# A change to a kernel

A Trainium2 kernel in Tile. Each change is traced through the code before it is run; then its result is given, and at the end why.

## The inputs

From the reference program:

~~~python
D_MODEL = 1024
BATCH = 1
SEQ = 512
DEPTH = 2
DEC_BATCH = 8
DEC_SEQ = 1
PAST_LEN = 2048
PAGE_SIZE = 128
N_A_LAYERS = DEPTH // 2
N_B_LAYERS = DEPTH - N_A_LAYERS
HEAD_DIM = 64
N_HEADS = D_MODEL // HEAD_DIM
N_KV_HEADS = 4
GROUP = N_HEADS // N_KV_HEADS
ROT_DIM = HEAD_DIM // 4
ROPE_THETA = 500000.0
WINDOW = 128
BLOCK = 128
CONV_WIDTH = 3
FFN_HIDDEN = -(-8 * D_MODEL // (3 * 256)) * 256
PLE_DIM = 256
RMS_EPS = 1e-6
NEG_INF = -1e30
kernel_name = "yoco_shortconv_swa_sink_decoder_step"
_drawn_inputs = setup_inputs
def setup_inputs(seed: int = 0) -> dict:
    key = jax.random.key(seed)
    ks = iter(jax.random.split(key, 40))
    f32 = jnp.float32
    def nrm(shape, scale):
        return jax.random.normal(next(ks), shape, f32) * scale
    w_buf = min(WINDOW, PAST_LEN)
    qw = N_HEADS * HEAD_DIM
    kvw = N_KV_HEADS * HEAD_DIM
    return {
        "x_prompt": nrm((BATCH, SEQ, D_MODEL), 1.0),
        "x_sample": nrm((DEC_BATCH, DEC_SEQ, D_MODEL), 1.0),
        "state_conv": nrm((N_A_LAYERS, DEC_BATCH, CONV_WIDTH - 1, D_MODEL), 1.0),
        "cache_k_win": nrm((DEC_BATCH, w_buf, N_KV_HEADS, HEAD_DIM), 1.0),
        "cache_v_win": nrm((DEC_BATCH, w_buf, N_KV_HEADS, HEAD_DIM), 1.0),
        "p_prompt": nrm((DEPTH, BATCH, SEQ, PLE_DIM), 1.0),
        "p_sample": nrm((DEPTH, DEC_BATCH, DEC_SEQ, PLE_DIM), 1.0),
        "norm_mix_g": 1.0 + nrm((DEPTH, D_MODEL), 0.02),
        "norm_ffn_g": 1.0 + nrm((DEPTH, D_MODEL), 0.02),
        "norm_ple_g": 1.0 + nrm((DEPTH, D_MODEL), 0.02),
        "kv_norm_g": 1.0 + nrm((D_MODEL,), 0.02),
        "final_norm_g": 1.0 + nrm((D_MODEL,), 0.02),
        "conv_w_in": nrm((N_A_LAYERS, D_MODEL, 3 * D_MODEL), D_MODEL ** -0.5),
        "conv_w": nrm((N_A_LAYERS, CONV_WIDTH, D_MODEL), CONV_WIDTH ** -0.5),
        "conv_w_out": nrm((N_A_LAYERS, D_MODEL, D_MODEL), D_MODEL ** -0.5),
        "w_k": nrm((D_MODEL, kvw), D_MODEL ** -0.5),
        "w_v": nrm((D_MODEL, kvw), D_MODEL ** -0.5),
        "w_q": nrm((N_B_LAYERS, D_MODEL, qw), D_MODEL ** -0.5),
        "sinks": nrm((N_B_LAYERS, N_HEADS), 0.5),
        "w_o": nrm((N_B_LAYERS, qw, D_MODEL), qw ** -0.5),
        "ffn_w_gate": nrm((DEPTH, D_MODEL, FFN_HIDDEN), D_MODEL ** -0.5),
        "ffn_w_up": nrm((DEPTH, D_MODEL, FFN_HIDDEN), D_MODEL ** -0.5),
        "ffn_w_down": nrm((DEPTH, FFN_HIDDEN, D_MODEL), FFN_HIDDEN ** -0.5),
        "ple_w_proj": nrm((DEPTH, PLE_DIM, D_MODEL), PLE_DIM ** -0.5),
        "ple_w_gate": nrm((DEPTH, D_MODEL, D_MODEL), D_MODEL ** -0.5),
    }
def setup_inputs(seed=0):
    import zlib
    import numpy as np
    out = dict(_drawn_inputs(seed))
    spreads = {}
    factors = {'norm_ffn_g': 3.933,
     'norm_ple_g': 64.0,
     'kv_norm_g': 8.374,
     'final_norm_g': 7.779,
     'sinks': 24.807}
    for name, (base, spread) in spreads.items():
        noise = np.random.default_rng([zlib.crc32(name.encode()), seed]).standard_normal(out[name].shape)
        drawn = base * np.exp(spread * noise) if base else spread * noise
        out[name] = __import__('jax').numpy.asarray(drawn.astype(out[name].dtype))
    for name, factor in factors.items():
        out[name] = (out[name] * factor).astype(out[name].dtype)
    return out
~~~

## The kernel

This version passes the check below. Lines that stand in the diff are not repeated here, as marked.

~~~python
from contextlib import ExitStack
import numpy as np
import concourse.bacc as bacc
import concourse.bass as bass
import concourse.tile as tile
from concourse import mybir
from concourse.bass_utils import run_bass_kernel_spmd
# ... lines 8 to 13 stand in the diff
D = 1024
S = 512
NB = 8
T = S + NB
TH = T // 2
KD = D // 128
FF = 2816
MF = FF // 128
PLE = 256
KP = PLE // 128
HD = 64
NH = 16
NKV = 4
GR = NH // NKV
WIN = 128
PAST = 2048
ROT = 16
# ... lines 31 to 39 stand in the diff
        sp = ctx.enter_context(tc.tile_pool(name="small", bufs=4))
        wr = ctx.enter_context(tc.tile_pool(name="wraw", bufs=3))
        wp = ctx.enter_context(tc.tile_pool(name="wpair", bufs=4))
        pp = ctx.enter_context(tc.tile_pool(name="ps2", bufs=1, space=bass.MemoryType.PSUM))
        pq = ctx.enter_context(tc.tile_pool(name="ps1", bufs=1, space=bass.MemoryType.PSUM))
# ... lines 45 to 51 stand in the diff
        banks = {"tags": "ABC", "i": 0}
        def ps2(name):
            tags = banks["tags"]
            banks["i"] += 1
            return pp.tile([128, 2, 512], F32, tag=tags[banks["i"] % len(tags)], name=name)
        def ps1(name, shape=None):
# ... lines 58 to 74 stand in the diff
        DTAGS = ["E2", "E3", "E4", "E5", "E0", "E1"] + [f"D{i}" for i in range(3, 11)]
        def dpairs(n, first, name):
            out, i = [], first
            while len(out) < n:
                tag = DTAGS[i]
                i += 1
                w = 1 if tag[0] == "E" else 2
                t = slot(tag, [128, w, 2, T], F32R, f"{name}{tag}")
                out += [(t[:, q, 0, :], t[:, q, 1, :]) for q in range(w)]
            return out[:n]
        def split_to(pair, src):
            A.copy(pair[0], src)
            V.tensor_tensor(pair[1], src, pair[0].bitcast(F32), ALU.subtract)
        def prep(pair, n, k):
            A.mul(pair[0], h[k], gain(n, k))
            V.scalar_tensor_tensor(pair[1], h[k], gain(n, k), pair[0].bitcast(F32), ALU.mult, ALU.subtract)
        def wsplit(w, name, step=8, dst=None):
            kt = w.shape[1]
            res = []
            for k0 in range(0, kt, step):
                n = min(step, kt - k0)
                raw = wr.tile([128, 8, 128], F32, tag="raw", name=f"{name}r{k0}")
                nc.sync.dma_start(raw[:, :n], w[:, k0:k0 + n, :])
                for q0 in range(0, n, 4):
                    q = min(4, n - q0)
                    if dst is None:
                        pr = wp.tile([128, 2, 4, 128], F32R, tag="pair", name=f"{name}p{k0 + q0}")
                    else:
                        pr = dst[:, :, k0 + q0:k0 + q0 + q]
                    A.copy(pr[:, 0, :q], raw[:, q0:q0 + q])
                    V.tensor_tensor(pr[:, 1, :q], raw[:, q0:q0 + q], pr[:, 0, :q].bitcast(F32), ALU.subtract)
                    res += [(pr[:, 0, i, :], pr[:, 1, i, :]) for i in range(q)]
            return res
        def dense(w, xs, name, mid=None, ws=None):
            ps = ps2(name)
# ... lines 110 to 116 stand in the diff
                    for c in range(2):
                        TE.matmul(ps[:, c, :TH], l, r[:, c * TH:(c + 1) * TH],
                                  start=(k == 0 and i == 0), stop=(k == n - 1 and i == 2))
            return ps[:, :, :TH]
# ... lines 121 to 136 stand in the diff
                    A.activation(acc, x, AF.Square)
                else:
                    sq = temp(f"sq{self.name}{k}")[:, :self.w]
# ... lines 140 to 176 stand in the diff
        def after(m, norm, nids, pairs):
            norm.add(m)
# ... lines 179 to 191 stand in the diff
        convw = const("convw", [128, 3, KD])
        cstate = const("cstate", [128, KD, 2, NB])
        tabc = const("tabc", [128, T])
        tabs = const("tabs", [128, T])
# ... lines 196 to 216 stand in the diff
            V.scalar_tensor_tensor(c[:, 1:S], u[:, 0:S - 1], w[1], c[:, 1:S], ALU.mult, ALU.add)
            V.scalar_tensor_tensor(c[:, 2:S], u[:, 0:S - 2], w[0], c[:, 2:S], ALU.mult, ALU.add)
            V.scalar_tensor_tensor(c[:, S:], cstate[:, j, 1, :], w[1], c[:, S:], ALU.mult, ALU.add)
            V.scalar_tensor_tensor(c[:, S:], cstate[:, j, 0, :], w[0], c[:, S:], ALU.mult, ALU.add)
# ... lines 221 to 227 stand in the diff
            dp = slot("DP", [128, KP, 2, T], F32R, f"p{i}")
            pe = [(dp[:, q, 0, :], dp[:, q, 1, :]) for q in range(KP)]
            hid = dpairs(MF, 0, f"hid{i}")
            for m in range(MF):
                pg = dense(a["w_gate"][i, m], fx, f"g{i}{m}", nf.finish if m == 0 else None)
                t = temp(f"tg{i}{m}")
                V.tensor_tensor(halves(t), pg, halves(nf.r), ALU.mult)
                A.activation(t, t, AF.Silu)
                pu = dense(a["w_up"][i, m], fx, f"u{i}{m}")
                u = temp(f"tu{i}{m}")
                V.tensor_tensor(halves(u), pu, halves(nf.r), ALU.mult)
                V.tensor_tensor(u, t, u, ALU.mult)
                split_to(hid[m], u)
            for q in range(KP):
                pt = temp(f"pt{i}{q}")
                nc.sync.dma_start(pt, a["pT"][i, :, q, :])
                split_to(pe[q], pt)
            px = [xpair(k, f"px{i}{k}") for k in range(KD)]
            nq = Norm(f"q{i}")
            for m in range(KD):
                pd = dense(a["w_down"][i, m], hid, f"d{i}{m}")
                resid(m, pd, nq, ((N_PLE0, N_PLE1)[i],), (px,))
            return px, pe, nq
        fx = [xpair(k, f"fx0{k}") for k in range(KD)]
        nf = Norm("f0")
        for m in range(KD):
            po = dense(a["w_out"][m], yx, f"po{m}")
            resid(m, po, nf, (N_FFN0,), (fx,))
# ... lines 256 to 265 stand in the diff
            V.tensor_tensor(h[m], h[m], t, ALU.add)
            after(m, nk, (N_KV, N_MIX1), (kx, mx))
        dp = slot("DP", [128, 2, T], F32, "rope")
        cr, sr = dp[:, 0, :], dp[:, 1, :]
        shuf = list(range(8, 16)) + list(range(0, 8)) + list(range(16, 32))
        ksm = cp.tile([128, 2, NB], F32, tag="ksm", name="ksm")
        vsm = cp.tile([128, 2, NB], F32, tag="vsm", name="vsm")
        qsm = cp.tile([128, 8, NB], F32, tag="qsm", name="qsm")
# ... lines 274 to 293 stand in the diff
            pk = dense(a["w_k"][p], kx, f"k{p}", nk.finish if p == 0 else None)
            if p == 0:
                r = nk.r
                V.tensor_tensor(cr, tabc, r, ALU.mult)
                V.tensor_tensor(sr, tabs, r, ALU.mult)
            t = rope(pk, f"k{p}", cp.tile([128, T], F32, tag="k32", name="k32") if p else None)
            nc.sync.dma_start(o["kw"][:, p, :], t[:, S - WIN:])
            G.tensor_copy(ksm[:, p, :], t[:, S:])
            kt32.append(t)
        vt = []
        for p in range(2):
            pv = dense(a["w_v"][p], kx, f"v{p}")
            t = cp.tile([128, T], F32, tag="r2", name="vt1") if p else temp("vt0")
            V.tensor_tensor(halves(t), pv, halves(r), ALU.mult)
            nc.sync.dma_start(o["vw"][:, p, :], t[:, S - WIN:])
            G.tensor_copy(vsm[:, p, :], t[:, S:])
            vt.append(t)
# ... lines 311 to 317 stand in the diff
            V.tensor_tensor(vv[:, 1, :, 0::2, :], ps, vv[:, 0, :, 0::2, :].bitcast(F32), ALU.subtract)
            return vv.rearrange("p x n e d -> p x n (e d)")
        vv0 = vsplit(0, "D9")
        kk0 = ksplit(0, "D8", kt32[0])
        qx = [None] * 8
        def qtile(t_):
# ... lines 324 to 335 stand in the diff
            w = nk_ * 128
            nm_ = f"{p}{n}{e}"
            ps = pp.tile([128, 4, 256], F32, tag="C", name=f"s{nm_}")
            for j in range(4):
                for i in range(2):
                    TE.matmul(ps[:, j, :w], qx[4 * p + j][:, e, n * 128:(n + 1) * 128], kt[:, e, i, kc],
                              start=(i == 0), stop=(i == 1))
            P = slot(f"E{e}", [128, 4, 256], F32, f"P{nm_}")
            mxs = sp.tile([128, 4], F32, tag="mxs", name=f"mxs{nm_}")
            for j in range(4):
                V.tensor_tensor_reduce(P[:, j, :w], ps[:, j, :w], mask[:, 256 - w:], 1.0, -3e38,
                                       ALU.add, ALU.max, mxs[:, j:j + 1])
            sk = sinkb[:, 8 * p + 4 * e:8 * p + 4 * e + 4]
            V.tensor_tensor(mxs, mxs, sk, ALU.max)
            nmx = sp.tile([128, 4], F32, tag="nmx", name=f"nmx{nm_}")
            V.tensor_scalar(nmx, mxs, -1.0, None, ALU.mult)
            es = sp.tile([128, 4], F32, tag="es", name=f"es{nm_}")
            V.tensor_tensor(es, sk, mxs, ALU.subtract)
            A.activation(es, es, AF.Exp)
            sm = sp.tile([128, 4], F32, tag="sm", name=f"sm{nm_}")
            for j in range(4):
                A.activation(P[:, j, :w], P[:, j, :w], AF.Exp, bias=nmx[:, j:j + 1], accum_out=sm[:, j:j + 1])
# ... lines 358 to 364 stand in the diff
                for j in range(4):
                    TE.transpose(pt[:, j * 128:(j + 1) * 128], P[:, j, c * 128:(c + 1) * 128], ident)
                A.copy(PT[0][:, c], pt)
                V.tensor_tensor(PT[1][:, c], pt, PT[0][:, c].bitcast(F32), ALU.subtract)
            for c in range(nk_):
                b = n - nk_ + 1 + c
                for i, (x, y) in enumerate(((0, 0), (0, 1), (1, 0))):
                    TE.matmul(po, vv[:, x, b, e * HD:e * HD + 128], PT[y][:, c],
                              start=(e == 0 and c == 0 and i == 0), stop=(e == 1 and c == nk_ - 1 and i == 2))
        def attn(p, kt, vv, oh, ol):
            for n in range(4):
                po = pq.tile([128, 512], F32, tag="o", bufs=1, name=f"av{p}{n}")
                for e in range(2):
                    unit(p, n, e, kt, vv, po)
                po = po.rearrange("p (j c) -> p j c", j=4)
                c = slice(n * 128, (n + 1) * 128)
                A.copy(oh[:, :, c], po)
                V.tensor_tensor(ol[:, :, c], po, oh[:, :, c].bitcast(F32), ALU.subtract)
        def otiles(p, th, tl):
            return slot(th, [128, 4, T], F32R, f"oh{p}"), slot(tl, [128, 4, T], F32R, f"ol{p}")
        for t_ in range(4):
            qtile(t_)
        banks["tags"] = "AB"
        o0 = otiles(0, "D3", "D10")
        attn(0, kk0, vv0, *o0)
        for t_ in range(4, 8):
            qtile(t_)
        kk1 = ksplit(1, "D4", kt32[1])
        vv1 = vsplit(1, "D5")
        ks = slot("D6", [128, 2, NB, WIN + 2], F32, "ks")
        for p in range(2):
            nc.sync.dma_start(ks[:, p, :, :WIN], a["kc"][:, p, :, :])
            G.tensor_copy(ks[:, p, :, WIN], ksm[:, p, :])
        vc = slot("D7", [128, NB, 256], F32, "vc")
        nc.sync.dma_start(vc, a["vc"])
# ... lines 400 to 406 stand in the diff
            for j in range(4):
                for e in range(2):
                    rows = slice(e * HD, (e + 1) * HD)
                    c0 = 8 * p + 4 * e + j
                    G.tensor_copy(qe[rows, c0:c0 + 7 * 144 + 1:144], qsm[rows, 4 * p + j, :])
            for b in range(NB):
                TE.matmul(psx[:, :WIN + 1], qe[:, b * 128:(b + 1) * 128], ks[:, p, b, :WIN + 1],
                          start=(p == 0 and b == 0), stop=(p == 1 and b == NB - 1))
        mxs = sp.tile([128, 1], F32, tag="smx", name="smx")
        V.tensor_reduce(mxs, psx[:, :WIN + 1], AX.X, ALU.max)
        V.tensor_tensor(mxs, mxs, sinkr, ALU.max)
        nmx = sp.tile([128, 1], F32, tag="snm", name="snm")
        V.tensor_scalar(nmx, mxs, -1.0, None, ALU.mult)
        es = sp.tile([128, 1], F32, tag="ses", name="ses")
        A.activation(es, sinkr, AF.Exp, bias=nmx)
        sm = sp.tile([128, 1], F32, tag="ssm", name="ssm")
        P = slot("X2", [128, T], F32, "sP")
        A.activation(P[:, :WIN + 1], psx[:, :WIN + 1], AF.Exp, bias=nmx, accum_out=sm)
# ... lines 425 to 444 stand in the diff
                src = sov[rows, p, :, 4 * e:4 * e + 4].rearrange("p b j -> p j b")
                A.copy(oh[rows, :, S:], src)
                V.tensor_tensor(ol[rows, :, S:], src, oh[rows, :, S:].bitcast(F32), ALU.subtract)
        attn(1, kk1, vv1, *o1)
        for m in range(KD):
            po = dense(a["w_o"][m, :, 0:4], [(o0[0][:, j], o0[1][:, j]) for j in range(4)], f"o0{m}")
            V.tensor_tensor(halves(h[m]), halves(h[m]), po, ALU.add)
        fx = [xpair(k, f"fx1{k}") for k in range(KD)]
        nf = Norm("f1")
        for m in range(KD):
            po = dense(a["w_o"][m, :, 4:8], [(o1[0][:, j], o1[1][:, j]) for j in range(4)], f"o1{m}")
# ... lines 456 to 483 stand in the diff
                products(ps[:, 1, :TH], wj[m], pe, cols)
                V.tensor_tensor(t, ps[:, 1, :TH], t, ALU.mult)
# ... lines 486 to 494 stand in the diff
    "cs": (128, KD, 2 + 2 * NB),
    "kw": (128, 2, WIN + NB),
    "vw": (128, 2, WIN + NB),
    "kc": (128, 2, NB, WIN),
    "vc": (WIN - 1, NB, 256),
}
def _wtiles(w):
    kin, kout = w.shape[-2:]
    w = w.reshape(w.shape[:-2] + (kin // 128, 128, kout // 128, 128))
    n = w.ndim - 4
    return w.transpose(tuple(range(n)) + (n + 2, n + 1, n, n + 3))
def _fmajor(x):
    t, f = x.shape
    return x.reshape(t, f // 128, 128).transpose(2, 1, 0)
def _tables():
    half = ROT // 2
    inv = np.power(np.float64(THETA), -np.arange(half, dtype=np.float64) / half).astype(np.float32)
    pos = np.concatenate([np.arange(S), np.full(NB, PAST)]).astype(np.float32)
    ang = (pos[:, None] * inv[None, :]).astype(np.float64)
    cos, sin = np.cos(ang).astype(np.float32).T, np.sin(ang).astype(np.float32).T
    c = np.ones((128, T), np.float32)
    s = np.zeros((128, T), np.float32)
    for b in (0, HD):
        c[b:b + half], c[b + half:b + ROT] = cos, cos
        s[b:b + half], s[b + half:b + ROT] = -sin, sin
    q = np.arange(WIN)[:, None]
    k = np.arange(2 * WIN)[None, :]
    ok = (q + WIN - k >= 0) & (q + WIN - k <= WIN)
    return c, s, np.where(ok, 0.0, NEG).astype(np.float32)
def _layout(i):
    i = {k: np.asarray(v) for k, v in i.items()}
    r = {}
    r["xT"] = _fmajor(np.concatenate([i["x_prompt"][0], i["x_sample"][:, 0]], 0))
    r["pT"] = np.stack([_fmajor(np.concatenate([i["p_prompt"][l, 0], i["p_sample"][l, :, 0]], 0)) for l in range(2)])
    w_in = i["conv_w_in"][0].reshape(D, 3, KD, 128)[:, [1, 2, 0]]
    r["w_in"] = _wtiles(w_in.transpose(0, 2, 1, 3).reshape(D, 3 * D))
    r["w_out"] = _wtiles(i["conv_w_out"][0])
    r["w_gate"] = _wtiles(i["ffn_w_gate"])
    r["w_up"] = _wtiles(i["ffn_w_up"])
    r["w_down"] = _wtiles(i["ffn_w_down"])
    r["w_pgate"] = _wtiles(i["ple_w_gate"])
    r["w_proj"] = _wtiles(i["ple_w_proj"])
    r["w_k"] = _wtiles(i["w_k"])
    r["w_v"] = _wtiles(i["w_v"])
    wq = i["w_q"][0].reshape(D, 2, 2, GR, HD).transpose(0, 1, 3, 2, 4).reshape(D, D)
    r["w_q"] = _wtiles(wq)
    wo = i["w_o"][0].reshape(2, 2, GR, HD, D).transpose(0, 2, 1, 3, 4).reshape(D, D)
    r["w_o"] = _wtiles(wo)
    g = np.stack([i["norm_mix_g"][0], i["norm_ffn_g"][0], i["norm_ple_g"][0], i["kv_norm_g"],
                  i["norm_mix_g"][1], i["norm_ffn_g"][1], i["norm_ple_g"][1], i["final_norm_g"]])
    r["gains"] = g.reshape(8, KD, 128).transpose(2, 0, 1)
    r["convw"] = i["conv_w"][0].reshape(3, KD, 128).transpose(2, 0, 1)
    r["cstate"] = i["state_conv"][0].reshape(NB, 2, KD, 128).transpose(3, 2, 1, 0)
    r["kc"] = i["cache_k_win"].reshape(NB, WIN, 2, 128).transpose(3, 2, 0, 1)
    r["vc"] = i["cache_v_win"].reshape(NB, WIN, 256).transpose(1, 0, 2)
    r["sinkb"] = np.broadcast_to(i["sinks"][0], (128, NH))
    r["sinkr"] = np.tile(i["sinks"][0], NB).reshape(128, 1)
    r["ident"] = np.eye(128, dtype=np.float32)
    r["tabc"], r["tabs"], r["mask"] = _tables()
    return {k: np.ascontiguousarray(v) for k, v in r.items()}
def kernel(**inputs):
    arrays = _layout(inputs)
    nc = bacc.Bacc("TRN2", target_bir_lowering=False, num_devices=1)
    a = {k: nc.dram_tensor(f"in_{k}", v.shape, mybir.dt.from_np(v.dtype), kind="ExternalInput").ap()
         for k, v in arrays.items()}
    o = {k: nc.dram_tensor(f"out_{k}", s, F32, kind="ExternalOutput").ap() for k, s in _OUTS.items()}
    _program(nc, a, o)
    res = run_bass_kernel_spmd(nc, [{f"in_{k}": v for k, v in arrays.items()}], core_ids=[0]).results[0]
    res = {k: np.asarray(res[f"out_{k}"]) for k in _OUTS}
    y = res["y"].transpose(2, 1, 0).reshape(T, D)
    cs = res["cs"].transpose(2, 1, 0).reshape(2 + 2 * NB, D)
    kw = res["kw"].transpose(2, 1, 0).reshape(WIN + NB, NKV, HD)
    vw = res["vw"].transpose(2, 1, 0).reshape(WIN + NB, NKV, HD)
    ksw = res["kc"].transpose(2, 3, 1, 0).reshape(NB, WIN, NKV, HD)
    vsw = np.concatenate([res["vc"].transpose(1, 0, 2).reshape(NB, WIN - 1, NKV, HD), vw[WIN:][:, None]], 1)
    c = np.ascontiguousarray
    return (c(y[:S][None]), c(y[S:][:, None]), c(cs[:2][None, None]),
            c(np.stack([cs[2 + NB:], cs[2:2 + NB]], 1)[None]),
            c(kw[:WIN][None]), c(vw[:WIN][None]), c(ksw), c(vsw))
~~~

## The check

Each version is built for the chip and then run in the instruction-level simulator with its race detector on. The run must end, and the outputs must be finite and agree with the reference within bounds. A version can fail by a data race, a semaphore race, a deadlock, NaN or inf, wrong values, a read of memory that it has not written, or a refusal by the build. The simulator fills memory that was never written with NaN and refuses most reads of bytes that still belong to an earlier tile. Tile gives a tile its slot at its first write; tiles of one tag take their slots in the order in which the code first writes them, while other ready work may be reordered; a deadlock over slots is found when the kernel is built.

## Change 1, to the kernel above

~~~diff
--- before.py
+++ after.py
@@ -8,6 +8,7 @@
 F32 = mybir.dt.float32
 F32R = mybir.dt.float32r
 I32 = mybir.dt.int32
+BF16 = mybir.dt.bfloat16
 AF = mybir.ActivationFunctionType
 ALU = mybir.AluOpType
 AX = mybir.AxisListType
@@ -31,9 +32,10 @@
 THETA = 500000.0
 EPS = 1e-6
 NEG = -1e30
+WARM = 9
 N_MIX0, N_FFN0, N_PLE0, N_KV, N_MIX1, N_FFN1, N_PLE1, N_FIN = range(8)
 def _program(nc, a, o):
-    with tile.TileContext(nc) as tc, ExitStack() as ctx:
+    with tile.TileContext(nc, schedule_with_timeline_sim=True) as tc, ExitStack() as ctx:
         cp = ctx.enter_context(tc.tile_pool(name="const", bufs=1))
         ap = ctx.enter_context(tc.tile_pool(name="acts", bufs=1))
         tp = ctx.enter_context(tc.tile_pool(name="temps", bufs=6))
@@ -45,7 +47,7 @@
         V, A, G, TE = nc.vector, nc.scalar, nc.gpsimd, nc.tensor
         def const(name, shape):
             t = cp.tile(shape, F32, tag=name, name=name)
-            G.dma_start(t, a[name])
+            nc.sync.dma_start(t, a[name])
             return t
         def temp(name, dt=F32, shape=None):
             return tp.tile(shape or [128, T], dt, tag="t", name=name)
@@ -58,17 +60,26 @@
             return pq.tile(shape or [128, 512], F32, tag="b", bufs=1, name=name)
         def halves(t):
             return t.rearrange("p (a c) -> p a c", a=2)
-        gains = const("gains", [128, 8, KD])
+        def slot(tag, shape, dt, name):
+            return ap.tile(shape, dt, tag=tag, name=name)
+        warm = sp.tile([128, 1], F32, tag="warm", bufs=1, name="warm")
+        G.memset(warm, 0.0)
+        A.copy(warm, warm)
+        zero = slot("E0", [128, 512], BF16, "zero")
+        G.memset(zero, 0.0)
+        pw = ps1("warmup")
+        for _ in range(WARM):
+            TE.matmul(pw, zero[:, :128], zero, start=True, stop=True)
         h = [cp.tile([128, T], F32, tag=f"h{k}", name=f"h{k}") for k in range(KD)]
         nc.sync.dma_start(h[0], a["xT"][:, 0, :])
-        ones = cp.tile([128, 1], F32, tag="ones", name="ones")
+        gains = cp.tile([128, 8, KD], F32, tag="gains", name="gains")
+        A.dma_start(gains, a["gains"])
+        ones = cp.tile([128, 128], F32, tag="ones", name="ones")
         G.memset(ones, 1.0 / D)
         g8 = cp.tile([128, KD], F32, tag="g8", name="g8")
         V.tensor_scalar(g8, gains[:, N_MIX1, :], HD ** -0.5, None, ALU.mult)
         def gain(n, k):
             return g8[:, k:k + 1] if n == N_MIX1 else gains[:, n, k:k + 1]
-        def slot(tag, shape, dt, name):
-            return ap.tile(shape, dt, tag=tag, name=name)
         def xpair(i, name):
             t = slot(f"X{i}", [128, 2, T], F32R, name)
             return t[:, 0, :], t[:, 1, :]
@@ -110,7 +121,7 @@
             ws = ws or wsplit(w, name)
             n = len(ws)
             for k in range(n):
-                if mid and k == 5:
+                if mid and k == 4:
                     mid()
                 (wh, wl), (xh, xl) = ws[k], xs[k]
                 for i, (l, r) in enumerate(((wh, xh), (wh, xl), (wl, xh))):
@@ -121,16 +132,16 @@
         def products(ps, ws, xs, cols, mid=None):
             n = len(ws)
             for k in range(n):
-                if mid and k == 5:
+                if mid and k == 4:
                     mid()
                 (wh, wl), (xh, xl) = ws[k], xs[k]
                 for i, (l, r) in enumerate(((wh, xh), (wh, xl), (wl, xh))):
                     TE.matmul(ps, l, r[:, cols], start=(k == 0 and i == 0), stop=(k == n - 1 and i == 2))
         class Norm:
-            def __init__(self, name, cols=slice(0, T), tag="r"):
-                self.name, self.cols, self.tag, self.n = name, cols, tag, 0
+            def __init__(self, name, cols=slice(0, T)):
+                self.name, self.cols, self.n = name, cols, 0
                 self.w = cols.stop - cols.start
-                self.acc = cp.tile([128, T], F32, tag="r2" if cols.start else "acc", name=f"acc{name}")
+                self.acc = cp.tile([128, T], F32, tag="acc" if cols.start or self.w == T else "r2", name=f"acc{name}")
             def add(self, k):
                 x, acc = h[k][:, self.cols], self.acc[:, :self.w]
                 if self.n == 0:
@@ -140,37 +151,46 @@
                     A.activation(sq, x, AF.Square)
                     V.tensor_tensor(acc, acc, sq, ALU.add)
                 self.n += 1
-            def finish(self):
-                nm_, w = self.name, self.w
-                q = 104 if w == T else 52
-                nq = w // q
-                ms = ps1(f"ms{nm_}", [128, 16])
-                for c in range(nq):
-                    TE.matmul(ms[:q, c:c + 1], self.acc[:, c * q:(c + 1) * q], ones, start=True, stop=True)
-                x, yi, y, e = (sp.tile([128, 8], d, tag=f"n{i}", bufs=1, name=f"n{i}{nm_}")[:q, :nq]
-                               for i, d in enumerate((F32, I32, F32, F32)))
-                V.tensor_scalar(x, ms[:q, :nq], EPS, None, ALU.add)
+            def newton(self, x, yi, y, e):
                 V.tensor_scalar(yi, x.bitcast(I32), 1, None, ALU.logical_shift_right)
                 V.tensor_scalar(y.bitcast(I32), yi, -1.0, 1597463007.0, ALU.mult, ALU.add)
                 for _ in range(3):
                     V.scalar_tensor_tensor(e, y, -0.5, y, ALU.mult, ALU.mult)
                     V.tensor_tensor(e, e, x, ALU.mult)
                     V.scalar_tensor_tensor(y, e, 1.5, y, ALU.add, ALU.mult)
+            def finish(self, half=None):
+                nm_ = f"{self.name}{half}"
+                if not half:
+                    self.r = cp.tile([128, T], F32, tag="r", name=f"r{nm_}")
+                x, yi, e = temp(f"x{nm_}"), temp(f"yi{nm_}", I32), temp(f"e{nm_}")
+                halves_ = (0, 1) if half is None else (half,)
+                for c in halves_:
+                    cols = slice(c * TH, (c + 1) * TH)
+                    ms = pq.tile([128, 512], F32, tag="ob"[c], name=f"ms{nm_}{c}")[:, :TH]
+                    TE.matmul(ms, ones, self.acc[:, cols], start=True, stop=True)
+                    V.tensor_scalar(x[:, cols], ms, EPS, None, ALU.add)
+                cols = slice(halves_[0] * TH, (halves_[-1] + 1) * TH)
+                self.newton(x[:, cols], yi[:, cols], self.r[:, cols], e[:, cols])
+            def finish_short(self):
+                nm_, w = self.name, self.w
+                q, at = 88, (0, 86, 172)
+                nq = len(at)
+                ms = ps1(f"ms{nm_}", [128, 16])
+                for c, t0 in enumerate(at):
+                    TE.matmul(ms[:q, c:c + 1], self.acc[:, t0:t0 + q], ones[:, :1], start=True, stop=True)
+                x, yi, y, e = (sp.tile([128, 8], d, tag=f"n{i}", bufs=1, name=f"n{i}{nm_}")[:q, :nq]
+                               for i, d in enumerate((F32, I32, F32, F32)))
+                V.tensor_scalar(x, ms[:q, :nq], EPS, None, ALU.add)
+                self.newton(x, yi, y, e)
                 yr = sp.tile([128, 2, 8], F32R, tag="nr", bufs=1, name=f"nr{nm_}")
                 V.tensor_copy(yr[:q, 0, :nq], y)
                 V.tensor_tensor(yr[:q, 1, :nq], y, yr[:q, 0, :nq].bitcast(F32), ALU.subtract)
-                r = self.r = cp.tile([128, T], F32, tag=self.tag, name=f"r{nm_}")
-                n0 = min(nq, 4)
-                for lo, hi, tag in ((0, n0, "o"), (n0, nq, "b")):
-                    if lo == hi:
-                        continue
-                    ps = pq.tile([128, 512], F32, tag=tag, name=f"rb{nm_}{lo}")
-                    for c in range(lo, hi):
-                        for i in range(2):
-                            TE.matmul(ps[:, (c - lo) * q:(c - lo + 1) * q],
-                                      yr[:q, i, c:c + 1].broadcast_to([q, 128]), identr[:q, :q],
-                                      start=(i == 0), stop=(i == 1))
-                    A.copy(r[:, lo * q:hi * q], ps[:, :(hi - lo) * q])
+                ps = pq.tile([128, 512], F32, tag="o", name=f"rb{nm_}")
+                for c, t0 in enumerate(at):
+                    for i in range(2):
+                        TE.matmul(ps[:, t0:t0 + q], yr[:q, i, c:c + 1].broadcast_to([q, 128]), identr[:q, :q],
+                                  start=(i == 0), stop=(i == 1))
+                self.r = ps[:, :w]
         def resid(m, ps, norm, nid, pair):
             V.tensor_tensor(halves(h[m]), halves(h[m]), ps, ALU.add)
             after(m, norm, nid, pair)
@@ -179,13 +199,22 @@
             for nid, pr in zip(nids, pairs):
                 prep(pr[m], nid, m)
         cx = [xpair(k, f"cx{k}") for k in range(KD)]
-        nm = Norm("c")
+        w00 = wsplit(a["w_in"][0], "w00", 4)
         prep(cx[0], N_MIX0, 0)
-        w00 = wsplit(a["w_in"][0], "w00", 4)
         for k in range(1, KD):
             nc.sync.dma_start(h[k], a["xT"][:, k, :])
         for k in range(1, KD):
             prep(cx[k], N_MIX0, k)
+        w01 = wsplit(a["w_in"][1], "w01")
+        nm = Norm("c")
+        sq = [temp(f"sqg{q}") for q in range(2)]
+        for q in range(5):
+            A.activation(sq[min(q, 1)], h[q], AF.Square)
+            if q:
+                G.tensor_tensor(sq[0], sq[0], sq[1], ALU.add)
+        for k in range(5, KD):
+            nm.add(k)
+        V.tensor_tensor(nm.acc, nm.acc, sq[0], ALU.add)
         ident = const("ident", [128, 128])
         identr = cp.tile([128, 128], F32R, tag="identr", name="identr")
         A.copy(identr, ident)
@@ -196,21 +225,24 @@
         mask = const("mask", [128, 2 * WIN])
         sinkb = const("sinkb", [128, NH])
         sinkr = const("sinkr", [128, 1])
-        for k in range(KD):
-            nm.add(k)
         cs = cp.tile([128, KD, 2 + 2 * NB], F32, tag="cs", name="cs")
         G.tensor_copy(cs[:, :, 2 + NB:], cstate[:, :, 1, :])
         yx = dpairs(KD, 0, "y")
         for j in range(KD):
             pc = dense(a["w_in"][3 * j], cx, f"pc{j}", ws=w00 if j == 0 else None)
-            px_ = dense(a["w_in"][3 * j + 1], cx, f"px{j}", nm.finish if j == 0 else None)
+            px_ = dense(a["w_in"][3 * j + 1], cx, f"px{j}", nm.finish if j == 0 else None, w01 if j == 0 else None)
             if j == 0:
                 r = nm.r
                 r2 = cp.tile([128, T], F32, tag="r2", name="r2")
                 V.tensor_tensor(r2, r, r, ALU.mult)
             u = temp(f"u{j}")
-            V.tensor_tensor(halves(u), px_, halves(r2), ALU.mult)
-            V.tensor_tensor(halves(u), pc, halves(u), ALU.mult)
+            if j == 0:
+                A.copy(halves(u), pc)
+                V.tensor_tensor(halves(u), px_, halves(u), ALU.mult)
+                V.tensor_tensor(u, u, r2, ALU.mult)
+            else:
+                V.tensor_tensor(halves(u), px_, halves(r2), ALU.mult)
+                V.tensor_tensor(halves(u), pc, halves(u), ALU.mult)
             w = [convw[:, q, j:j + 1] for q in range(3)]
             c = temp(f"c{j}")
             A.mul(c, u, w[2])
@@ -221,7 +253,12 @@
             G.tensor_copy(cs[:, j, :2 + NB], u[:, S - 2:])
             V.tensor_tensor(c, c, r, ALU.mult)
             pb = dense(a["w_in"][3 * j + 2], cx, f"pb{j}")
-            V.tensor_tensor(halves(c), pb, halves(c), ALU.mult)
+            if j == 0:
+                b0 = temp("b0")
+                A.copy(halves(b0), pb)
+                V.tensor_tensor(c, b0, c, ALU.mult)
+            else:
+                V.tensor_tensor(halves(c), pb, halves(c), ALU.mult)
             split_to(yx[j], c)
         nc.sync.dma_start(o["cs"], cs)
         def ffn(i, fx, nf):
@@ -256,10 +293,15 @@
         px, pe, nq = ffn(0, fx, nf)
         kx, mx = dpairs(KD, 0, "kx"), dpairs(KD, 7, "mx")
         nk = Norm("k")
-        for m in range(KD):
-            pg = dense(a["w_pgate"][0, m], px, f"pg0{m}", nq.finish if m == 0 else None)
+        pg = {}
+        for i in range(KD + 2):
+            if i < KD:
+                pg[i] = dense(a["w_pgate"][0, i], px, f"pg0{i}", nq.finish if i == 0 else None)
+            m = i - 2
+            if m < 0:
+                continue
             t = temp(f"tq0{m}")
-            V.tensor_tensor(halves(t), pg, halves(nq.r), ALU.mult)
+            V.tensor_tensor(halves(t), pg[m], halves(nq.r), ALU.mult)
             A.activation(t, t, AF.Sigmoid)
             pj = dense(a["w_proj"][0, m], pe, f"pj0{m}")
             V.tensor_tensor(halves(t), pj, halves(t), ALU.mult)
@@ -274,20 +316,23 @@
         def rope(ps, name, t=None):
             q = temp(f"{name}a")
             V.stream_shuffle(halves(q), ps, shuf)
-            V.tensor_tensor(q, q, sr, ALU.mult)
+            G.tensor_tensor(q, q, sr, ALU.mult)
             t = temp(f"{name}b") if t is None else t
             V.tensor_tensor(halves(t), ps, halves(cr), ALU.mult)
-            V.tensor_tensor(t, t, q, ALU.add)
+            G.tensor_tensor(t, t, q, ALU.add)
             return t
-        def dup(dst, src, e):
-            nc.sync.dma_start(dst[(1 - e) * HD:(2 - e) * HD].bitcast(F32), src[e * HD:(e + 1) * HD].bitcast(F32))
+        def move(dst, d, src, e):
+            nc.sync.dma_start(dst[d * HD:(d + 1) * HD].bitcast(F32), src[e * HD:(e + 1) * HD].bitcast(F32))
+        def stage(t, name):
+            x = tuple(temp(f"{name}{i}", F32R) for i in "hl")
+            split_to(x, t)
+            return x
         def ksplit(p, tag, t):
             kt = slot(tag, [128, 2, 2, T], F32R, f"kk{p}")
-            for e in range(2):
-                rows = slice(e * HD, (e + 1) * HD)
-                A.copy(kt[rows, e, 0], t[rows])
-                V.tensor_tensor(kt[rows, e, 1], t[rows], kt[rows, e, 0].bitcast(F32), ALU.subtract)
-                dup(kt[:, e], kt[:, e], e)
+            for i, x in enumerate(stage(t, f"ks{p}")):
+                for e in range(2):
+                    for d in range(2):
+                        move(kt[:, e, i], d, x, e)
             return kt
         kt32 = []
         for p in range(2):
@@ -311,7 +356,7 @@
         def vsplit(p, tag):
             vv = slot(tag, [128, 2, 4, 3, HD], F32R, f"vv{p}")
             G.memset(vv[:, :, :, 1, :].bitcast(F32), 0.0)
-            ps = ps1(f"vps{p}", [128, 4, 2, HD])
+            ps = ps2(f"vps{p}")[:, 0].rearrange("p (n e d) -> p n e d", n=4, e=2)
             for n in range(4):
                 TE.transpose(ps[:, n].rearrange("p e d -> p (e d)"), vt[p][:, n * 128:(n + 1) * 128], ident)
             A.copy(vv[:, 0, :, 0::2, :], ps)
@@ -324,12 +369,10 @@
             qx[t_] = q2 = slot(f"X{t_}", [128, 2, T], F32R, f"q{t_}")
             t = rope(dense(a["w_q"][t_], mx, f"q{t_}"), f"q{t_}")
             G.tensor_copy(qsm[:, t_, :], t[:, S:])
-            lo = temp(f"qlo{t_}", F32R)
+            hi, lo = stage(t, f"qs{t_}")
             for e in range(2):
-                rows = slice(e * HD, (e + 1) * HD)
-                A.copy(q2[rows, e], t[rows])
-                V.tensor_tensor(lo[rows], t[rows], q2[rows, e].bitcast(F32), ALU.subtract)
-                dup(q2[:, e], lo, e)
+                move(q2[:, e], e, hi, e)
+                move(q2[:, e], 1 - e, lo, e)
         def unit(p, n, e, kt, vv, po):
             nk_ = 1 if n == 0 else 2
             kc = slice(max(n - 1, 0) * 128, (n + 1) * 128)
@@ -358,7 +401,12 @@
             V.tensor_tensor(sm, sm, es, ALU.add)
             V.reciprocal(sm, sm)
             for j in range(4):
-                V.tensor_scalar(P[:, j, :w], P[:, j, :w], sm[:, j:j + 1], None, ALU.mult)
+                if j in (1, 2):
+                    A.mul(P[:, j, :w], P[:, j, :w], sm[:, j:j + 1])
+                elif j == 3:
+                    G.tensor_scalar(P[:, j, :w], P[:, j, :w], sm[:, j:j + 1], 1.0, ALU.mult, ALU.mult)
+                else:
+                    V.tensor_scalar(P[:, j, :w], P[:, j, :w], sm[:, j:j + 1], None, ALU.mult)
             PT = [slot(f"E{2 + 2 * e + i}", [128, 2, 512], F32R, f"PT{nm_}{i}") for i in range(2)]
             for c in range(nk_):
                 pt = ps1(f"pt{nm_}{c}")
@@ -400,7 +448,8 @@
         nc.sync.dma_start(o["kc"], ks[:, :, :, 1:WIN + 1])
         nc.sync.dma_start(o["vc"], vc[1:])
         o1 = otiles(1, "D8", "D9")
-        psx = ps1("psx")
+        pse = ps2("pse")
+        psx, pst = pse[:, 0], pse[:, 1]
         for p in range(2):
             qe = slot(f"X{p}", [128, NB * 128], F32, f"qe{p}")
             G.memset(qe, 0.0)
@@ -425,20 +474,28 @@
         V.tensor_tensor(sm, sm, es, ALU.add)
         V.reciprocal(sm, sm)
         V.tensor_scalar(P[:, :WIN + 1], P[:, :WIN + 1], sm, None, ALU.mult)
-        pst = ps1("pst")
         TE.transpose(pst[:, :128], P[:, :128], ident)
         TE.matmul(pst[:, 128:256], P[:, WIN:WIN + 1].broadcast_to([128, 128]), ident, start=True, stop=True)
-        pts = slot("X3", [128, 2, T], F32, "sPT")[:, 0, :]
-        V.tensor_copy(pts[:, :256], pst[:, :256])
-        pso = ps1("pso", [128, 2, NB, 8])
-        sov = cp.tile([128, 2, NB, 8], F32, tag="so", name="so")
+        pt8 = slot("X3", [128, NB, 128], F32, "pt8")
+        G.memset(pt8, 0.0)
+        diag = pt8.rearrange("p b c -> p (b c)")[:, :NB * 144 - 128].rearrange("p (b c) -> p b c", c=16)[:, ::9]
+        V.tensor_copy(diag, pst[:, :128].rearrange("p (b c) -> p b c", b=NB))
+        pnew = cp.tile([128, 128], F32, tag="pnew", name="pnew")
+        V.tensor_copy(pnew, pst[:, 128:256])
+        pso = pse[:, 0, 256:512]
+        for b in range(NB):
+            TE.matmul(pso, pt8[:, b], vc[:, b], start=(b == 0), stop=(b == NB - 1))
+        so = sp.tile([128, 256], F32, tag="so", bufs=1, name="so")
+        V.tensor_copy(so, pso)
+        pot = pse[:, 1, 256:512].rearrange("p (g c) -> p g c", g=2)
         for p in range(2):
-            for b in range(NB):
-                TE.matmul(pso[:, p, b, :], vc[:, b, p * 128:(p + 1) * 128],
-                          pts[:, b * 16 + 8 * p:b * 16 + 8 * p + 8], start=True, stop=True)
-            nw = pts[:, 128:256].rearrange("p (b c) -> p b c", b=NB)[:, :, 8 * p:8 * p + 8]
-            V.tensor_tensor(sov[:, p], nw, vsm[:, p, :].unsqueeze(2).broadcast_to([128, NB, 8]), ALU.mult)
-        V.tensor_tensor(sov, sov, pso, ALU.add)
+            TE.transpose(pot[:, p], so[:, p * 128:(p + 1) * 128], ident)
+        sov = cp.tile([128, 2, NB, 8], F32, tag="sov", name="sov")
+        for p in range(2):
+            hs = slice(8 * p, 8 * p + 8)
+            V.tensor_tensor(sov[:, p], pnew.rearrange("p (b c) -> p b c", b=NB)[:, :, hs],
+                            vsm[:, p, :].unsqueeze(2).broadcast_to([128, NB, 8]), ALU.mult)
+            V.tensor_tensor(sov[:, p], sov[:, p], pot[:, p].rearrange("p (b c) -> p b c", b=NB)[:, :, hs], ALU.add)
         for p, (oh, ol) in enumerate((o0, o1)):
             for e in range(2):
                 rows = slice(e * HD, (e + 1) * HD)
@@ -456,28 +513,36 @@
             resid(m, po, nf, (N_FFN1,), (fx,))
         banks["tags"] = "ABC"
         px, pe, nq = ffn(1, fx, nf)
-        wj = []
-        for m in range(0, KD, 2):
-            t = slot(DTAGS[m // 2], [128, 2, 2, KP, 128], F32R, f"wj{m}")
-            for q in range(2):
-                wsplit(a["w_proj"][1, m + q], f"wj{m + q}", dst=t[:, q])
-                wj.append([(t[:, q, 0, k], t[:, q, 1, k]) for k in range(KP)])
-        wg = [wsplit(a["w_pgate"][1, m], f"wg{m}") for m in range(2)]
-        for m in range(2, KD):
-            t = slot(f"D{1 + m}", [128, 2, KD, 128], F32R, f"wg{m}")
-            wg.append([(t[:, 0, k], t[:, 1, k]) for k in range(KD)])
-            wsplit(a["w_pgate"][1, m], f"wg{m}", dst=t)
+        wj, wg = [], []
+        def load_last(m):
+            if m % 2 == 0:
+                t = slot(DTAGS[m // 2], [128, 2, 2, KP, 128], F32R, f"wj{m}")
+                for q in range(2):
+                    wsplit(a["w_proj"][1, m + q], f"wj{m + q}", dst=t[:, q])
+                    wj.append([(t[:, q, 0, k], t[:, q, 1, k]) for k in range(KP)])
+            if m < 2:
+                wg.append(wsplit(a["w_pgate"][1, m], f"wg{m}"))
+            else:
+                t = slot(f"D{1 + m}", [128, 2, KD, 128], F32R, f"wg{m}")
+                wg.append([(t[:, 0, k], t[:, 1, k]) for k in range(KD)])
+                wsplit(a["w_pgate"][1, m], f"wg{m}", dst=t)
         def out_y(ny):
-            for k in range(KD):
-                t = temp(f"y{k}{ny.name}")[:, :TH]
-                V.scalar_tensor_tensor(t, h[k][:, ny.cols], gain(N_FIN, k), ny.r[:, :TH], ALU.mult, ALU.mult)
-                nc.sync.dma_start(o["y"][:, k, ny.cols], t)
+            for k in range(0, KD, 2):
+                t = temp(f"y{k}{ny.name}", shape=[128, 2, TH])
+                for q in range(2):
+                    V.scalar_tensor_tensor(t[:, q], h[k + q][:, ny.cols], gain(N_FIN, k + q), ny.r, ALU.mult, ALU.mult)
+                nc.sync.dma_start(o["y"][:, k:k + 2, ny.cols], t)
         def last(c, mid):
             cols = slice(c * TH, (c + 1) * TH)
-            ny = Norm(f"y{c}", cols, "k32")
+            ny = Norm(f"y{c}", cols)
             for m in range(KD):
+                if c == 0:
+                    if m == 0:
+                        load_last(0)
+                    if m + 1 < KD:
+                        load_last(m + 1)
                 ps = ps2(f"pg1{m}{c}")
-                products(ps[:, 0, :TH], wg[m], px, cols, mid if m == 0 else None)
+                products(ps[:, 0, :TH], wg[m], px, cols, mid.get(m))
                 t = temp(f"tq1{m}{c}")[:, :TH]
                 V.tensor_tensor(t, ps[:, 0, :TH], nq.r[:, cols], ALU.mult)
                 A.activation(t, t, AF.Sigmoid)
@@ -486,9 +551,9 @@
                 V.tensor_tensor(h[m][:, cols], h[m][:, cols], t, ALU.add)
                 ny.add(m)
             return ny
-        ny0 = last(0, nq.finish)
-        ny1 = last(1, lambda: (ny0.finish(), out_y(ny0)))
-        ny1.finish()
+        ny0 = last(0, {0: lambda: nq.finish(0), 3: lambda: nq.finish(1)})
+        ny1 = last(1, {1: lambda: (ny0.finish_short(), out_y(ny0))})
+        ny1.finish_short()
         out_y(ny1)
 _OUTS = {
     "y": (128, KD, T),
~~~

### Trace

1. Hunks, in order.
- `BF16`, `WARM = 9`, `schedule_with_timeline_sim=True`.
- `const` loads move from GpSimd to the sync queue.
- Warm-up: `warm`, `zero` (tag E0, bf16), nine matmuls into `pw` (PSUM tag b); `gains` by ScalarE DMA; `ones` becomes [128,128].
- `mid` fires at k == 4.
- `Norm`: new `acc` tag rule; `finish` uses PSUM tags o/b and three temps; `finish_short` leaves `r` in PSUM tag o.
- Prologue: `w01` preloaded, squares summed through `sq[0..1]`.
- Conv j == 0: extra copies, temp `b0`.
- PLE layer 0: `pg` issued two trips ahead, PSUM tags A/B/C.
- `rope` partly on GpSimd; `move`/`stage` replace `dup`.
- `vps` moves to `ps2`; `qtile` uses `stage`.
- Softmax scaling spread over three engines.
- Sample attention: `pse`, `pt8` (X3), `pnew`, `so`, `sov`.
- Last layer: `load_last`, paired `out_y`, split `finish`.

2. Warm-up. `G.memset(zero, 0.0)` precedes the matmuls. Both operands are bf16 and the output is 512 fp32, one bank. `pw` has no reader, so tag b frees after the ninth matmul. PSUM holds A, B, C at two banks each plus o and b: 8 of 8 banks.

3. Prologue. Does preloading `w01` exhaust tag `pair` (bufs=4)? `w00` with step 4 makes two pairs, and `w01` with step 8 makes two (q0 = 0, 4). That is four, and `pc0` frees the first two without needing another pair. For the squares, q=0 writes `sq[0]`, and q=1..4 write `sq[1]` and add it. `nm.add(5)` has n == 0 and writes `acc`; 6 and 7 add. All eight `h[k]` are counted once.

4. `finish`. `ones` holds 1/D in every entry, so each output partition gets the mean over the 128 partitions of `acc`, 260 columns per half. `if not half` is true for None and 0, so `finish(1)` reuses the `r` made by `finish(0)`. `last(0)` reads `nq.r[:, 0:260]`, which `finish(0)` writes at k == 4 of m = 0, before the first read. Columns 260..520 are written at m = 3 of `last(0)` and first read in `last(1)`.

5. Conv j == 0. The result is u = px·pc·r², the same product as the other branch. Each VectorE instruction has at most one PSUM input, since `u` and `b0` are SBUF copies.

6. PLE lookahead, PSUM tags. `banks["tags"]` is "ABC" here, and `ps2` steps one tag per call in a pool with `bufs=1`. `nq.finish` uses `pq`, so it does not advance the counter. With a, b, c as the rotation from `pg0`:
- i=0: pg0 → a. i=1: pg1 → b.
- i=2: pg2 → c; m=0 reads pg0; pj0 → a.
- i=3: pg3 → b; m=1 reads pg1; pj1 → c.
- i=4: pg4 → a; m=2 reads pg2; pj2 → b.
- i=9 (last): m=7 reads pg7, then pj7.

pj0 needs pg0 released, and `V.tensor_tensor(halves(t), pg[m], halves(nq.r), ALU.mult)` for m=0 stands before it. pg3 needs pg1 released, whose reader stands later in the code and is the first write of `tq01`. Can that write move ahead? It must follow the first write of `tq00` on tag "t". Between the two, `after(0, ...)` calls `norm.add(0)` with n == 0, which writes `acc` directly and takes no temp, and `prep` takes none. So `tq01` can be written early and pg3 gets b.

7. Same question for pj1. It needs slot c, held by pg2. The only reader of pg2 is the m=2 multiply, which is the first write of temp `tq02`. On tag "t" the code order of first writes is `tq00`, `tq01`, `sqk1`, `tq02`. `sqk1` comes from `after(1, nk, ...)`: n is 1, so the branch `sq = temp(f"sq{self.name}{k}")` and `A.activation(sq, x, AF.Square)` runs with x = `h[1]`. That read follows `V.tensor_tensor(h[m], h[m], t, ALU.add)`, which follows `V.tensor_tensor(halves(t), pj, halves(t), ALU.mult)` reading pj1. Tiles of one tag are first written in code order, so the chain is:
- pj1 waits for slot c.
- Slot c waits for the write of `tq02`.
- `tq02` waits for the first write of `sqk1`.
- `sqk1` waits for the updated `h[1]`.
- `h[1]` waits for pj1.

The six buffers of `tp` do not help, because the constraint is order and not count. In the earlier loop each `pg` was read before the next `ps2` call, so no such edge existed. This is a closed cycle over slots, independent of timing.

8. `rope`, `stage`, `move`. The GpSimd operands `q`, `sr`, `t` are all SBUF; the two PSUM reads stay on VectorE. `kt[:, e, i]` receives rows e of the hi or lo part in both partition halves, as `dup` gave. `q2[:, e]` gets hi in rows e and lo in rows 1−e, the old layout. Both DMA sides are bitcast to F32, so there is no cast on the sync queue. A `qtile` takes four temps of the six.

9. Softmax scaling. `P` and `sm` are SBUF, so the GpSimd form for j = 3 touches no PSUM, and its extra factor is 1.0. The four j slices are disjoint.

10. Sample attention. `NB * 144 - 128` = 1024, the full row, giving 64 blocks of 16. `::9` picks blocks 0, 9, …, 63, at offsets 144b: b=0 → 0, b=3 → 432 = 3·128 + 48, b=7 → 1008..1024, in bounds. So `pt8[:, b]` holds batch b's 16 heads in columns 16b onward and zeros elsewhere from the memset. `pso` shares a bank with `psx`. The Trainium skill, "PSUM — Partial Sum Buffer", states that a first matmul clears the written-bits of its bank and not the data; the `psx` group has ended before `pso` starts, because `pt8` derives from it. The `pot` transposes give [feature, (b, head)], and `hs` selects heads 8p..8p+8, matching the old `pso` layout. `pse` takes A or B while `unit` uses C.

11. Last layer. `wg0` and `wg1` hold all four `pair` slots to the end, while every other `wsplit` in `load_last` has a `dst` and needs only `raw`. `ny0.acc` takes tag r2, so `nq.acc` stays on "acc" until `finish(1)`; `ny1.acc` follows it. In `finish_short`, `at` = 0, 86, 172 with q = 88 ends at 260. The overlapping columns 86–87 and 172–173 are overwritten by the next `start=True` matmul with the same tokens' values. `out_y` has one PSUM input, `ny.r`, and its temp is 2·260·4 = 2080 bytes, the tag's size.

12. SBUF grows by about 2 KiB per partition (`ones`, `pnew`, `so`). The total is not formed here.

13. Weighing. Steps 2–5 and 8–11 close on their own lines. Step 7 gives a cycle among PSUM tag c, temp `tq02`, temp `sqk1` and pj1 that holds on every schedule. A deadlock over slots is found at build time, ahead of any race or value check. A space refusal is only possible, so it ranks below. The forecast is a deadlock in the layer-0 PLE loop at m = 1.

Verdict before the run: it deadlocks (chance of passing: 10 in 100).

### Result

The version deadlocked.

~~~text
DeadlockException: Deadlock detected!
Tile pj01_6538 (needed by I-6544, InstMatmult from kernel.py::129) is waiting for a slot of tag 'A' of pool 'ps2' (bufs=1); all of that tag's slots are held by pg02_6393.
Tile pj02_6625 (needed by I-6631, InstMatmult from kernel.py::129) is waiting for a slot of tag 'C' of pool 'ps2' (bufs=1); all of that tag's slots are held by pg03_6478.
Tile pj03p0_6715 (needed by I-6716, InstTensorCopy from kernel.py::115) is waiting for a slot of tag 'pair' of pool 'wpair' (bufs=4); all of that tag's slots are held by pg05p0_6655, pg05p4_6658, pj01p0_6541, pj02p0_6628.
Tile pg07r0_6827 (needed by I-6828, InstDMACopy from kernel.py::108) is waiting for a slot of tag 'raw' of pool 'wraw' (bufs=3); all of that tag's slots are held by pg06r0_6740, pj03r0_6713, pj04r0_6800.
If the tiles on a line above must be live at the same time, raise bufs= for their tag or give some of them another tag.
  line 626, in kernel: _program(nc, a, o)
  line 38, in _program: with tile.TileContext(nc, schedule_with_timeline_sim=True) as tc, ExitStack() as ctx:
~~~

## Trying a fix

Step 7 found it: the message's first line, `pj01_6538` waiting for tag 'A' (bufs=1) held by `pg02_6393`, is its slot c. `pj02` behind `pg03` on 'C' repeats it one trip on. Reading each gate product before the next `ps2` call breaks the cycle and keeps the two-trip lookahead.

~~~diff
--- before.py
+++ after.py
@@ -297,11 +297,12 @@
         for i in range(KD + 2):
             if i < KD:
-                pg[i] = dense(a["w_pgate"][0, i], px, f"pg0{i}", nq.finish if i == 0 else None)
+                ps = dense(a["w_pgate"][0, i], px, f"pg0{i}", nq.finish if i == 0 else None)
+                pg[i] = t = temp(f"tq0{i}")
+                V.tensor_tensor(halves(t), ps, halves(nq.r), ALU.mult)
+                A.activation(t, t, AF.Sigmoid)
             m = i - 2
             if m < 0:
                 continue
-            t = temp(f"tq0{m}")
-            V.tensor_tensor(halves(t), pg[m], halves(nq.r), ALU.mult)
-            A.activation(t, t, AF.Sigmoid)
+            t = pg[m]
             pj = dense(a["w_proj"][0, m], pe, f"pj0{m}")
             V.tensor_tensor(halves(t), pj, halves(t), ALU.mult)
~~~

Every PSUM tile of the loop now has its reader before the next `ps2` call, so `pj01` finds `pg02` already read in code order. The lookahead moves to SBUF: three `tq0` temps live at once, and a square only after one is dead, within the six of tag "t"; the three of `finish` end before `tq00`. No space is added. The remaining risk is a later fault that the deadlock hid, such as a race. Chance of passing: 82 in 100.

The patched version passed the check.

The run confirms that reading each gate product before the next `ps2` call cures the fault; the patched version was not run on a chip. The two-trip lookahead stays, and no ordering is added to silence the check. What it costs is room in the temps: finished sigmoids now wait there, up to three of the six buffers, counted in code order. The check ran the version whole, so no other hunk is proven alone.

## Why change 1 failed

The rule comes from `ps2`: its tags rotate within the pool `pp`, which has `bufs=1`, so a new tile waits for the last read of the tile that held its tag before. That read has to stand earlier in the code, or else depend on nothing that the new tile feeds. Before the change each `pg` was read directly after its `dense` call, which kept the order. This concerns slots, not data.

On a chip. The build stops while the instructions are being ordered, so no program exists and nothing reaches a chip.

The trace in hindsight. The forecast was right. Step 7 decided it, on the rotation of step 6. One phrase of step 4 is false, without bearing on the forecast: with `ones` at 1/D the matmul gives the sum of `acc` over its 128 partitions divided by 1024, which is the mean square over the D features and an eighth of the mean over the 128 partitions. In step 11 the words "to the end" reach too far: the pairs of `wg0` and `wg1` are last read at m = 0 and m = 1 of `last(1)`, and since no later tile asks for tag `pair`, nothing turns on it. The link from the m = 2 temp to the `sq` temp rests on the tag-order rule and is not named in the message. Step 12 left the SBUF total unformed; the patched version, differing only in this loop, settles that the kernel fits and that the lines read in steps 2–5 and 8–11 pass the check in the simulator, which says nothing of the chip.

To carry over. When a loop is changed to issue matmuls ahead through a rotating set of `bufs=1` PSUM tags, write out the tag of every allocation and check that each tag's previous holder is read earlier in the code. If the reader stands later, check that nothing it needs depends on the waiting matmul: not its inputs, not the slot of its output tile, and not a tile that must be written before that output on the same tag.
